# A change to a kernel

A Trainium2 kernel in raw Bass. Each change is traced through the code before it is run; then its result is given, and at the end why.

## The inputs

From the reference program:

~~~python
D_MODEL = 1024
BATCH = 1
SEQ = 256
DEPTH = 1
D_MIX = D_MODEL
C_CONV = D_MIX // 4
C_POOL = D_MIX // 4
C_ATTN = D_MIX - C_CONV - C_POOL
DIFF_HEADS = 4
DIFF_HEAD_DIM = C_ATTN // (2 * DIFF_HEADS)
CONV_WIDTH = 31
POOL_WINDOWS = (2, 4, 8, 16)
POOL_GROUP = C_POOL // len(POOL_WINDOWS)
N_IN = 2 * C_CONV + C_POOL + 3 * C_ATTN
N_EXPERT_GROUPS = 4
EXPERTS_PER_GROUP = 4
N_EXPERTS = N_EXPERT_GROUPS * EXPERTS_PER_GROUP
D_EXPERT = D_MODEL // 4
MOE_TOP_K = 2
ATTN_BLOCK = 128
NORM_EPS = 1e-6
DEPTH_2 = 2
HEAD_DIM = 64
A_Q_HEADS = 8
A_KV_HEADS = 2
WINDOW = 128
B_HEADS = 8
WIN_ROWS = 8
WIN_COLS = 16
QCOLS = 16
KCOLS = QCOLS + WIN_COLS
C_Q_HEADS = 8
C_KV_HEADS = 2
A_Q = A_Q_HEADS * HEAD_DIM
A_KV = A_KV_HEADS * HEAD_DIM
B_W = B_HEADS * HEAD_DIM
C_Q = C_Q_HEADS * HEAD_DIM
C_KV = C_KV_HEADS * HEAD_DIM
BRANCH_WIDTH = A_Q
N_BRANCH = 3
IN_SIZES = (A_Q, A_KV, A_KV, B_W, B_W, B_W, C_Q, C_KV, C_KV, N_BRANCH * D_MODEL)
D_FF = 2816
META = 16
BLOCK = 128
def setup_inputs(seed=0):
    out = dict(first_inputs(seed))
    for name, value in second_inputs(seed + 1).items():
        if name != "x":
            out[name + "_2"] = value
    return out
def setup_inputs(seed=0):
    import zlib
    import numpy as np
    out = dict(_drawn_inputs(seed))
    spreads = {}
    factors = {'conv_b': 3.695,
     'conv_ln_g': 4.726,
     'conv_ln_b': 7.047,
     'conv_pw_b': 3.74,
     'pool_scale': 3.844,
     'q_norm_g': 4.844,
     'k_norm_g': 4.341,
     'router_g_b': 8.0,
     'router_e_b': 8.0,
     'ffn1_norm_2': 6.122,
     'mix_norm_2': 8.0,
     'sink_a_2': 8.0,
     'rpb_b_2': 6.469,
     'qnorm_c_2': 8.0,
     'knorm_c_2': 8.0,
     'ffn2_norm_2': 6.295,
     'final_norm_2': 2.726}
    for name, (base, spread) in spreads.items():
        noise = np.random.default_rng([zlib.crc32(name.encode()), seed]).standard_normal(out[name].shape)
        drawn = base * np.exp(spread * noise) if base else spread * noise
        out[name] = __import__('jax').numpy.asarray(drawn.astype(out[name].dtype))
    for name, factor in factors.items():
        out[name] = (out[name] * factor).astype(out[name].dtype)
    return out
~~~

## The kernel

This version passes the check below. Parts that the changes do not touch are left out, as marked.

~~~python
from contextlib import ExitStack
import numpy as np
import concourse.bass as bass
from concourse import mybir
F32 = mybir.dt.float32
F32R = mybir.dt.float32r
I32 = mybir.dt.int32
ALU = mybir.AluOpType
ACT = mybir.ActivationFunctionType
AX = mybir.AxisListType
P = 128
D = 1024
KD = D // P
# ... lines 14 to 30 left out
RING = 4
AHEAD = 3
# ... lines 33 to 41 left out
STREAM = CHUNKS + AHEAD
# ... lines 43 to 63 left out
QKV_EVENT_LIST = [e for t in range(QKV_T) for e in QKV_EVENTS.get(t, [])]
# ... lines 65 to 75 left out
B1_EVENTS = [("router", 0), ("gates_turn", 0)] + [("gates_cast", e) for e in range(8)]
# ... lines 77 to 79 left out
PAIRS = 12
# ... lines 81 to 130 left out
def build(nc, stream, xT, cols, mats, b1mats, rpbz, u_rows, out):
    with ExitStack() as ctx:
# ... lines 133 to 157 left out
        PS = ctx.enter_context(nc.psum_tensor("PS", [P, 8, 512], F32))
# ... lines 159 to 213 left out
        hi_done, lo_done = sem("hi_done"), sem("lo_done")
        chunk_used = sem("chunk_used")
        out_free = sem("out_free")
# ... lines 217 to 259 left out
        out1_even = sem("out1_even")
# ... lines 261 to 298 left out
        def pair_hi(act, l, p):
            act.wait_ge(pv_out, l * PAIRS + p + 1)
# ... lines 301 to 307 left out
        def sig(act, ob, l, k, nt):
            j = BRANCH_ORDER[k][1] * KD + BRANCH_ORDER[k][0]
            act.wait_ge(out_free, ob + (FFN_UP + KD + QKV_T + j + 1))
# ... lines 311 to 321 left out
        def pair_lo(dve, l, p):
            dve.wait_ge(o_hi_done, l * PAIRS + p + 1)
# ... lines 324 to 391 left out
        def _(act):
            def split_hi(n, slot):
                if isinstance(n, int):
                    act.wait_ge(raw_landed[slot], 16 * (n // RING + 1))
                    if n >= RING:
                        act.wait_ge(chunk_used, n - RING + 1)
                else:
                    act.wait_ge(raw_landed[slot], 4 * n + (16 - 4 * slot))
                    act.wait_ge(chunk_used, n - (RING - 1))
                act.activation(w_hi[:, slot, :], raw[:, slot, :], ACT.Copy).then_inc(hi_done, 1)
            def norm_hi(v, m, o, n_tok=L):
                act.wait_ge(out_free, o + 1)
# ... lines 404 to 406 left out
            def ffn_up(c0, slot0, o, tiles, n_tok, one_split=False):
# ... lines 408 to 411 left out
                def turn(c, o, f, first):
                    for s in range(4):
                        if not (first and s < 3 and one_split):
                            split_hi(c + (s + AHEAD), (slot0 + s + AHEAD) % RING)
# ... lines 416 to 419 left out
                        if s % 2 == 1 and not (first and s == 1 and one_split):
                            act.wait_ge(out_free, o + s)
# ... lines 422 to 429 left out
            def down(c0, slot0, o, kt, v, beside=None):
                for c in range(kt * KD // BLK):
                    split_hi(c0 + (c + AHEAD), (slot0 + c + AHEAD) % RING)
# ... lines 433 to 472 left out
            def exp1(hd):
                for m in range(2):
                    for qt in range(2):
                        k, e = (qt + 1) * P, 2 * m + qt
                        act.wait_ge(logits1_ready, 4 * hd + e + 1)
                        act.activation(B1S(hd, m, qt, k), B1S(hd, m, qt, k), ACT.Exp, scale=-1.0, bias=b1c(hd, e),
                                       accum_out=b1c(hd, 4 + e)).then_inc(exp1_done, 1)
            def probs1_out(hd):
                act.wait_ge(turned1_done, hd + 1)
                act.activation(probs1(hd), PS[:, pair_bank(hd, 1), 0:3 * P], ACT.Copy).then_inc(probs1_copied, 1)
# ... lines 483 to 514 left out
                    act.activation(Y[:, i, :], YC[:, i, :], ACT.Silu, scale=col[:, C_LNG + i:C_LNG + i + 1],
                                   bias=col[:, C_LNB + i:C_LNB + i + 1]).then_inc(conv_act, 1)
            def conv_mix_hi():
                act.wait_ge(misc_out, MISC_AT["pointwise"] + 1)
                for i in range(2):
                    act.activation(a_hi[:, i, 0:SEQ], PS[:, misc_bank("pointwise"), i * SEQ:(i + 1) * SEQ], ACT.Identity,
                                   bias=col[:, C_PWB + i:C_PWB + i + 1]).then_inc(conv_hi, 1)
            def pool_mix_hi():
                act.wait_ge(pool_out, 1)
                for i in range(2):
                    act.activation(a_hi[:, 2 + i, 0:SEQ], pool_acc(i), ACT.Copy,
                                   scale=col[:, C_PS + i:C_PS + i + 1]).then_inc(pool_hi, 1)
            def h_square(m):
                act.wait_ge(out_free, m + 1)
                act.activation(squares[:, m, :], h[:, m, 0:SEQ], ACT.Square).then_inc(h_squared, 1)
            for c in range(IN1 + OUT1):
                if 0 < c <= IN1 and IN1_ORDER[c - 1][0] in "qk":
                    head_tile(c - 1)
                if c == 1:
                    half_split_hi(2, 0)
                    half_split_hi(2, 1)
                    for m in range(KD // 2 + 1, KD):
                        square_in(m)
                    split_hi(AHEAD, AHEAD)
                if c == 6:
                    act.wait_ge(lam_exp, 1)
                    act.activation(lam_e, lam_sum, ACT.Exp).then_inc(lam_exp, 1)
# ... lines 542 to 549 stand in the diff
                if c == 10:
                    probs1_out(1)
                    o_square(0)
                    conv_gates(1)
                if c == 11:
                    o_square(1)
                if c == 13:
                    conv_out()
                if c == 14:
                    head_mix_hi(0)
                    head_mix_hi(1)
                    conv_square()
                if c == 16:
                    conv_silu()
# ... lines 564 to 578 stand in the diff
                    head_mix_hi(2)
                    head_mix_hi(3)
                if c == 0:
                    continue
                if c < IN1 + OUT1 - 4:
                    split_hi(c + AHEAD, (c + AHEAD) % RING)
                    continue
                j = c - (IN1 + OUT1 - 4)
                norm_hi(1, 2 * j, 2 * j)
                h_square(2 * j)
                if j < 3:
                    split_hi(c + AHEAD, (c + AHEAD) % RING)
                norm_hi(1, 2 * j + 1, 2 * j + 1)
                h_square(2 * j + 1)
            for n in (IN1 + OUT1 + 2, IN1 + OUT1 + 3):
                split_hi(n, n % RING)
            act.activation(gate_sel, col[0:48, C_SEL:C_SEL + 16], ACT.Copy)
            act.activation(router_cols(420, 1), zero, ACT.Exp)
            act.wait_ge(rstd_spread, 1)
            act.activation(rstd[:, 0:SEQ], PS[:, 7, 0:SEQ], ACT.Copy).then_inc(rstd_done, 1)
            act.wait_ge(router_centred, 1)
            act.activation(router_cols(196, 8), router_cols(196, 8), ACT.Exp).then_inc(router_exp, 1)
            act.wait_ge(router_centred, 2)
            act.activation(router_cols(204, 10), router_cols(204, 10), ACT.Exp).then_inc(router_exp, 1)
            split_hi(IN1 + OUT1 + 4, (IN1 + OUT1 + 4) % RING)
            act.wait_ge(out_free, OUT1 + 1)
            act.activation(S_sb[:, 0, 0, 0:SEQ], S_sb[:, 0, 0, 0:SEQ], ACT.Silu).then_inc(act_done, 1)
            act.wait_ge(aux_out, B1E["gates_turn", 0] + 1)
            act.activation(gates_T, PS[0:48, 5, 0:SEQ], ACT.Copy).then_inc(gates_hi, 1)
            split_hi(IN1 + OUT1 + 5, (IN1 + OUT1 + 5) % RING)
# ... lines 609 to 622 left out
            def final_gain(m):
                act.wait_ge(out_free, OUTS - KD + m + 1)
# ... lines 625 to 630 left out
            for l in range(LAYERS):
                nt, units = tokens(l), meta_units(l)
                cb = l * LAYER_C + B1_CHUNKS
                ob = l * LAYER_O + B1_OUTS
                sl, bk = B2S, 0
                ffn_up(cb, sl, ob, FT, L)
                down(cb + FFN_UP, (sl + FFN_UP) % RING, ob + FFN_UP, FT, l * 3 + 3)
                c, o = FFN_C, FFN_UP + KD
                def swap(k):
                    act.wait_ge(out_free, ob + (o + QKV_AT[SWAP_SOURCE[k]] + 1))
# ... lines 641 to 643 left out
                for t, (kind, i) in enumerate(QKV_ORDER):
                    split_hi(cb + (c + t + AHEAD), (sl + c + t + AHEAD) % RING)
                    if kind in ("kC", "qC"):
                        e = 0 if kind == "kC" else 1 + i
                        act.wait_ge(out_free, ob + (o + t + 1))
# ... lines 649 to 656 left out
                def exp_tile(p, b, qt):
                    i = 4 * (p % 2) + 2 * b + qt
                    tile = S4[:, p % 2, b, qt, 0:L]
                    act.wait_ge(logits_ready, l * 48 + 4 * p + 2 * b + qt + 1)
                    act.activation(tile, tile, ACT.Exp, scale=-1.0, bias=minp[:, i:i + 1],
                                   accum_out=sump[:, i:i + 1]).then_inc(exp_done, nexp.up())
                def turned0(p):
                    act.wait_ge(turned0_out, l * PAIRS + p + 1)
# ... lines 665 to 673 left out
                        act.activation(summ[:, 1:2], minm[:, 0:1], ACT.Exp,
                                       bias=col[:, bass.ds(l * 9 + (C_SINK + 8), 1)]).then_inc(m_exp_done, 1)
                def m_turned(m):
                    act.wait_ge(m_turned_out, l * 3 + m + 1)
                    if m == 1:
                        act.activation(PTm[MV:MV + META, 0:192], PS[0:META, 6, 0:192], ACT.Copy).then_inc(m_probsT, 2)
                        return
                    act.activation(PTm, PS[:, 6, 0:256], ACT.Copy).then_inc(m_probsT, 1)
                    act.activation(PTm2[MV:MV + META, :], PS[0:META, 6, 256:384], ACT.Copy).then_inc(m_probsT, 1)
                def load_bias(p):
                    for b in range(2):
                        src = bass.AP(rpbz.tensor, l * (8 * 512 * P) + (2 * (p - 4) + b) * (512 * P), [[512, P], [256, 2], [1, 256]])
                        act.dma_start(biasB[:, b, :, 0:SEQ], src).then_inc(bias_landed[b], 16)
                def meta_queries(m):
                    if m == 2:
                        act.wait_ge(roped, l * 10 + 10)
                    act.activation(q_meta[:, m // 2, :].rearrange("p (t i) -> p t i", t=4),
                                   qk[:, (R_QA, None, R_QC)[m]:(R_QA, None, R_QC)[m] + 4, SEQ:L], ACT.Copy).then_inc(q_meta_done, 1)
                act.wait_ge(roped, l * 10 + 5)
                if units:
                    meta_queries(0)
                for s in range(PAIRS + 1):
                    if s - 2 in units:
                        m_turned(units[s - 2])
                    if s == 7 and units:
                        meta_queries(2)
                    if s - 3 in units:
# ... lines 701 to 715 stand in the diff
                            act.activation(snkp[:, i:i + 2], minp[:, i:i + 2], ACT.Exp,
                                           bias=col[:, bass.ds(l * 9 + (C_SINK + s + 4 * b), 1)]).then_inc(exp_done, nexp.up())
                    if 3 <= s < 7:
                        load_bias(s + 1)
                    if s - 1 in units:
                        m_exp(units[s - 1])
                    for j in (2 * s, 2 * s + 1):
                        split_hi(cb + (c + j + AHEAD), (sl + c + j + AHEAD) % RING)
                assert nexp.n == 56
                for k in range(4):
                    sig(act, ob, l, k, nt)
                c, o = c + GATE_T, o + GATE_T
                done = 4
                def mixed_hi(m):
                    act.wait_ge(mixed_ready, l * KD + m + 1)
                    act.activation(a_hi[:, 12 + m, 0:nt], S_sb[:, m % 2, 0, 0:nt], ACT.Copy).then_inc(mix_hi_done, 1)
                for s in range(BRANCH_C):
                    if s == 1:
                        pair_hi(act, l, PAIRS - 1)
                    split_hi(cb + (c + s + AHEAD), (sl + c + s + AHEAD) % RING)
                    while done < min(24, 2 * s + 6):
                        sig(act, ob, l, done, nt)
                        done += 1
                    for u in (2 * s - 2, 2 * s - 1):
                        if u > 0 and BRANCH_ORDER[u][1] == 2:
                            mixed_hi(BRANCH_ORDER[u][0])
                mixed_hi(KD - 1)
                c, o = c + BRANCH_C, o + 3 * KD
                for m in range(OUT_C):
                    split_hi(cb + (c + m + AHEAD), (sl + c + m + AHEAD) % RING)
                    norm_hi(l * 3 + 4, m, ob + (o + m), nt)
                c, o = c + OUT_C, o + KD
                ffn_up(cb + c, (sl + c) % RING, ob + o, FT, nt)
                down(cb + (c + FFN_UP), (sl + c + FFN_UP) % RING, ob + (o + FFN_UP), FT, l * 3 + 5 if l < LAYERS - 1 else None,
# ... lines 750 to 753 left out
        def _(pe):
# ... lines 755 to 774 left out
            def chunk8(n, slot, o, bk, n_tok, xh, xl, ready=None, lag=4, within=None):
                pe.wait_ge(lo_done, n + 1)
                if not isinstance(o, int) or o >= lag:
                    pe.wait_ge(out_free, o - (lag - 1))
# ... lines 779 to 807 left out
            def down(cb, slot0, ob, bk0, kt, n_tok, abase, beside=None):
                blk = 0
                for m in range(KD):
                    for k in range(kt):
# ... lines 812 to 814 left out
                        if k == 0:
                            pe.wait_ge(out_free, ob + (m - 3))
# ... lines 817 to 969 left out
            def beside_in(c):
# ... lines 971 to 983 left out
                if c == 8:
                    turn1(0)
                if c == 9:
                    pv1(0)
                    turn1(1)
                if c == 10:
                    pv1(1)
                if c == 12:
                    conv()
                if c == 13:
                    o_turn(0)
                    o_turn(1)
                    conv_mean()
                if c == 14:
                    conv_var()
                    head_sums(1)
                if c == 15:
                    conv_spread()
                    head_spread(2)
                if c == 16:
                    head_spread(3)
                    values_turn(1)
                    scores1(2)
                if c == 17:
                    pointwise()
                    scores1(3)
                if c == 18:
# ... lines 1011 to 1018 stand in the diff
            for _ in range(7):
                pe.matmul(PS[:, 7, 0:SEQ], S_f[:, 0:P], S_f[:, P:P + SEQ], start=True, stop=True)
            for c in range(IN1):
                in_chunk(c)
                beside_in(c)
            def mix_ready(kt):
                if kt < 2:
                    pe.wait_ge(conv_lo, kt + 1)
                elif kt < 4:
                    pe.wait_ge(pool_lo, kt - 1)
                else:
                    pe.wait_ge(head_lo, kt - 3)
            for i in range(2):
                pe.wait_ge(in_free[i], IN1 // 2)
            for x, kt in enumerate(KEYS_A):
                n = IN1 + x
                pe.wait_ge(lo_done, n + 1)
                mix_ready(kt)
                for m in (2, 3, 6, 7, 0, 4, 1, 5):
                    if x == 0 and m < 2:
                        pe.wait_ge(misc_free[m], len(MISC) // 2)
                    mm = pe_out1(n, m, m, kt, x == 0 and m < 4, False)
                mm.then_inc(chunk_used, 1)
                beside_in(n)
            def router(k):
                pe.wait_ge(out_free, k + 1)
                for u in range(2):
# ... lines 1046 to 1051 stand in the diff
                    mm = pe_out1(n, 4 * m + x, 2 * j + m, KEYS_B[x], False, x == 3)
                if xs[-1] == 3:
                    if m == 0:
                        mm.then_inc(out1_even, 1)
                    else:
                        mm.then_inc(chunk_used, 1)
            for j in range(2):
                pe.wait_ge(lo_done, IN1 + 4 + j + 1)
                for x in (0, 1):
                    if j == 0:
                        mix_ready(KEYS_B[x])
                for m in range(2):
                    out1_part(j, m, (0, 1))
                if j == 0:
                    o_turn(2)
                    o_turn(3)
            for x in (2, 3):
                mix_ready(KEYS_B[x])
            for j in range(KD // 2):
                if j >= 2:
# ... lines 1072 to 1079 stand in the diff
                b = aux_begin()
                pe.wait_ge(squares_summed, 2)
                for u in range(2):
                    pe.matmul(PS[:, b, 64 + 2 * u:66 + 2 * u], acc[:, u * P:(u + 1) * P], ones[:, 0:2], start=False, stop=False,
                              skip_group_check=True)
                pe.wait_ge(h_squared, KD)
                for u in range(2):
                    mm = pe.matmul(PS[:, b, 64 + 2 * u:66 + 2 * u], squares[:, KD - 1, u * P:(u + 1) * P], ones[:, 0:2],
                                   start=False, stop=True, skip_group_check=True)
                aux_end(mm)
            def beside_first_turn(s):
                if s == 1:
                    pe.wait_ge(rs_ready, 1)
                    for u in range(2):
                        mm = pe.matmul(PS[:, 7, u * P:(u + 1) * P], router_cols(402 + u, 1).to_broadcast([P, P]), ident,
                                       start=True, stop=True, skip_group_check=True)
                    mm.then_inc(rstd_spread, 1)
                if s == 3:
                    b = aux_begin()
                    pe.wait_ge(gates_ready, 1)
                    for u in range(2):
                        mm = pe.transpose(PS[0:48, b, u * P:(u + 1) * P], router_cols(272 + 64 * u, 48), ident)
                    aux_end(mm)
            def gates_cast(half):
                if half == 0:
                    pe.wait_ge(aux_free, B1E["gates_turn", 0] + 1)
# ... lines 1106 to 1122 left out
            for l in range(LAYERS):
                nt, units = tokens(l), meta_units(l)
                cb = l * LAYER_C + B1_CHUNKS
                ob = l * LAYER_O + B1_OUTS
                sl, bk = B2S, B2B
                ab = l * (2 * FT) + MOE_T
                ffn_up(cb, sl, ob, bk, FT, L, l * 3 + 2)
                down(cb + FFN_UP, (sl + FFN_UP) % RING, ob + FFN_UP, (bk + FFN_UP) % 4, FT, L, ab)
                c, o = FFN_C, FFN_UP + KD
                nv = 0
                for t, (kind, i) in enumerate(QKV_ORDER):
                    chunk8(cb + (c + t), (sl + c + t) % RING, ob + (o + t), (bk + o + t) % 4, nt if kind[0] == "q" else L, x_hi, x_lo,
                           (x_lo_done, (l * 3 + 3) * KD) if t == 0 else None)
                    for what, i in QKV_EVENTS.get(t, []):
                        if what == "stat":
                            stat(l * 3 + 3)
                            continue
                        b = aux_begin()
                        if what == "v":
                            pe.wait_ge(out_free, ob + (o + QKV_AT["v", i] + 1))
# ... lines 1143 to 1159 left out
                pe.wait_ge(out_free, ob + (o - 2))
# ... lines 1161 to 1179 left out
                def turn1(p):
                    pe.wait_ge(probs_ready, l * 24 + 2 * p + 2)
                    pe.wait_ge(probsT_act, l * PAIRS + p + 1)
# ... lines 1183 to 1186 left out
                    if p > 0:
                        pe.wait_ge(o_lo_done, l * PAIRS + p)
# ... lines 1189 to 1191 left out
                def pv(p):
                    typ, t, _, _ = pair_tiles(p)
                    pe.wait_ge(probsT_dve, l * (2 * PAIRS) + 2 * p + 2)
# ... lines 1195 to 1204 left out
                def m_scores(m):
                    for b in range(2):
                        r = 64 * b
                        if m != 1:
                            mm = pe.matmul(PS[r:r + 64, 6, 0:L], q_meta[r:r + 64, m // 2, :],
                                           qk[r:r + 64, (R_KA, None, R_KC)[m], :], start=True, stop=True)
                            continue
# ... lines 1212 to 1241 left out
                def gate(j):
                    chunk8(cb + (c + j), (sl + c + j) % RING, ob + (o + j), j % 2, nt, x_hi, x_lo, lag=2)
                for s in range(PAIRS):
                    if units.get(s) in (0, 2):
                        pe.wait_ge(q_meta_done, l * 2 + units[s] // 2 + 1)
# ... lines 1247 to 1250 left out
                    else:
                        if s - 1 in units:
                            pe.wait_ge(m_logits_ready, l * 3 + units[s - 1] + 1)
                        if s - 2 in units:
                            pe.wait_ge(m_probsT, l * 6 + 2 * units[s - 2] + 2)
                        if s - 3 in units:
                            pe.wait_ge(m_lo_done, l * 3 + units[s - 3] + 1)
# ... lines 1258 to 1261 left out
                        if s - 1 in units:
                            pe.wait_ge(m_probs_ready, l * 3 + units[s - 1] + 1)
                        pv(s - 1)
                    if s in units:
                        m_scores(units[s])
                    if s - 1 in units:
                        m_turn(units[s - 1])
                    if s - 2 in units:
                        m_pv(units[s - 2])
                turn0(PAIRS - 1)
                c, o = c + GATE_T, o + GATE_T
                pe.wait_ge(logits_ready, l * 48 + 48)
                for u, (m, n) in enumerate(BRANCH_ORDER):
                    s = u // 2
                    if u == 2:
                        turn1(PAIRS - 1)
                    if u == 3:
                        pv(PAIRS - 1)
                    if u % 2 == 0:
                        pe.wait_ge(lo_done, cb + (c + s + 1))
                    pe.wait_ge(out_free, ob + (o + u - 3))
                    if m == 0:
                        pe.wait_ge(o_lo_done, l * PAIRS + 4 * n + 4)
                        if units:
                            pe.wait_ge(m_lo_done, l * 3 + n + 1)
                    for k in range(4):
                        mm = product(PS[:, (bk + o + u) % 4, 0:nt], (sl + c + s) % RING, 4 * (u % 2) + k,
# ... lines 1289 to 1292 left out
                for m in range(OUT_C):
                    chunk8(cb + (c + m), (sl + c + m) % RING, ob + (o + m), (bk + o + m) % 4, nt,
                           a_hi[:, 12:20, :], a_lo[:, 12:20, :], (mix_lo_done, l * KD) if m == 0 else None)
                c, o = c + OUT_C, o + KD
                ffn_up(cb + c, (sl + c) % RING, ob + o, (bk + o) % 4, FT, nt, l * 3 + 4)
                down(cb + (c + FFN_UP), (sl + c + FFN_UP) % RING, ob + (o + FFN_UP), (bk + o + FFN_UP) % 4, FT, nt, ab + FT)
# ... lines 1299 to 1306 left out
            pe.wait_ge(out_free, OUTS - 3)
# ... lines 1308 to 1321 left out
        def _(dve):
# ... lines 1323 to 1327 left out
            def split_lo(n, slot):
                dve.wait_ge(hi_done, n + 1)
                dve.tensor_tensor(w_lo[:, slot, :], raw[:, slot, :], w_hi[:, slot, :].bitcast(F32),
                                  ALU.subtract).then_inc(lo_done, 1)
# ... lines 1332 to 1358 left out
            def residual(v, m, o, bk, coef, n_tok):
                dve.scalar_tensor_tensor(h[:, m, 0:n_tok], PS[:, bk, 0:n_tok], coef, h[:, m, 0:n_tok],
                                         ALU.mult, ALU.add).then_inc(out_free, 1)
                if v is not None:
                    dve.wait_ge(out_free, o + 1)
                    norm_lo(v, m)
            ff = Count()
            def ffn_up(cb, slot0, ob, bk0, tiles, n_tok, v=None, experts=None, one_split=False, beside=None):
# ... lines 1367 to 1370 left out
                def turn(c, o, i, first):
                    f = i * 2
                    for s in range(4):
                        if not (first and s < 3 and one_split):
                            split_lo(c + (s + AHEAD), (slot0 + s + AHEAD) % RING)
# ... lines 1376 to 1384 left out
                        if s % 2 == 0:
                            if first and s == 0 and experts == 0:
                                dve.wait_ge(rstd_done, 2)
                            dve.tensor_tensor(S_sb[:, b, 0, 0:n_tok], ps, rstd[:, 0:n_tok], ALU.mult).then_inc(out_free, 1)
                            if first and s == 0 and beside is not None:
                                beside()
                            continue
                        scale = rstd[:, 0:n_tok] if experts is None else gates_bc[:, bass.ds(i + experts, 1), :]
                        up = S_sb[:, b, 1:2, 0:n_tok]
                        if experts is None:
                            dve.tensor_tensor(S_sb[:, b, 1, 0:n_tok], ps, scale, ALU.mult).then_inc(out_free, 1)
                        else:
                            dve.tensor_tensor(up, PS[:, (bk0 + s) % 4:(bk0 + s) % 4 + 1, 0:n_tok], scale, ALU.mult).then_inc(out_free, 1)
                        dve.wait_ge(out_free, o + (s + 1))
# ... lines 1399 to 1410 left out
            def down(cb, slot0, ob, bk0, kt, coef, v, n_tok, beside=None):
                for c in range(kt * KD // BLK):
                    split_lo(cb + (c + AHEAD), (slot0 + c + AHEAD) % RING)
# ... lines 1414 to 1442 left out
            for n in range(1, AHEAD):
# ... lines 1444 to 1505 left out
            def mix_probs(hd):
                dve.wait_ge(exp1_done, 4 * (hd + 1))
                step(dve.reciprocal(b1c(hd, 8, 4), b1c(hd, 4, 4)))
                step(dve.tensor_scalar(b1c(hd, 10, 2), b1c(hd, 10, 2), lam, None, ALU.mult))
                for qt in range(2):
                    k = (qt + 1) * P
                    step(dve.tensor_scalar(B1S(hd, 1, qt, k), B1S(hd, 1, qt, k), b1c(hd, 10 + qt), None, ALU.mult))
                for qt in range(2):
                    k = (qt + 1) * P
                    dve.scalar_tensor_tensor(B1S(hd, 0, qt, k), B1S(hd, 0, qt, k), b1c(hd, 8 + qt), B1S(hd, 1, qt, k),
                                             ALU.mult, ALU.subtract).then_inc(probs1_mixed, 1)
# ... lines 1517 to 1570 left out
            def out1_tile(m):
                if m % 2 == 0:
                    dve.wait_ge(out1_even, m // 2 + 1)
                else:
                    dve.wait_ge(chunk_used, IN1 + 4 + m // 2 + 1)
                dve.scalar_tensor_tensor(h[:, m, 0:SEQ], out1_acc(m), 1.0, h[:, m, 0:SEQ], ALU.mult, ALU.add).then_inc(out_free, 1)
                dve.wait_ge(out_free, m + 1)
            for c in range(IN1 + OUT1):
                if 0 < c <= IN1:
                    kind, i = IN1_ORDER[c - 1]
                    if kind == "v":
                        in_tile(c - 1, v_stage[:, i % 2, :])
                    if kind == "a":
                        in_tile(c - 1, qk[:, 10 + i, 0:SEQ])
                    if kind == "g":
                        in_tile(c - 1, qk[:, 12 + i, 0:SEQ])
                    if kind == "p":
                        dve.wait_ge(conv_input, 2)
                        in_tile(c - 1, UP[:, i, 16:L])
                if c == 3:
                    first_mean_square()
                if c == 5:
                    head_roots(0)
                if c == 6:
                    head_scale(0)
                    head_scale(1)
                    dve.wait_ge(lam_exp, 2)
                    step(dve.tensor_tensor(lam, lam_e[:, 0:1], lam_e[:, 1:2], ALU.subtract))
# ... lines 1599 to 1606 stand in the diff
                if c == 12:
                    o_norms(0)
                if c == 14:
                    head_mix_lo(0)
                    head_mix_lo(1)
                    conv_centre()
                if c == 15:
                    conv_roots()
                    head_roots(1)
                if c == 16:
                    conv_scale()
                    head_scale(2)
# ... lines 1619 to 1626 stand in the diff
                    mix_probs(3)
                if c == 21:
                    pool_mix_lo()
                    o_norms(1)
                if c == 22:
                    head_mix_lo(2)
                    head_mix_lo(3)
                if c < IN1 + OUT1 - 4:
                    split_lo(c + AHEAD, (c + AHEAD) % RING)
                    continue
                j = c - (IN1 + OUT1 - 4)
# ... lines 1638 to 1646 stand in the diff
            LG = router_cols(0, 40).rearrange("p (r x) -> p r x", r=10)
            LGt = router_cols(0, 40).rearrange("p (t r x) -> p t r x", t=2, r=5)
            o1, o2, rest = (router_cols(40 + 40 * i, 40).rearrange("p (r x) -> p r x", r=10) for i in range(3))
            o1t = router_cols(40, 40).rearrange("p (t r x) -> p t r x", t=2, r=5)
            m1, m2, first = router_cols(160, 10), router_cols(170, 10), router_cols(180, 10)
            g_exp = router_cols(196, 8).rearrange("p (t x) -> p t x", t=2)
            diff = router_cols(204, 10)
            gp, den, w2 = router_cols(214, 2), router_cols(216, 10), router_cols(226, 10)
            gates = router_cols(236, 32).rearrange("p (t r x) -> p t r x", t=2, r=4)
            gates2 = router_cols(272, 128).rearrange("p (t y e) -> p t y e", t=2, y=2)
            ms_t, rs_t, t0_t, t1_t = (router_cols(400 + 2 * i, 2) for i in range(4))
            rank = col[:, C_FIRST:C_FIRST + 4].unsqueeze(1).to_broadcast([P, 10, 4])
            step(dve.memset(router_cols(272, 128), 0.0))
            b = aux_bank()
            step(dve.tensor_scalar(ms_t.unsqueeze(2), PS[:, b, 64:68].rearrange("p (u x) -> p u x", u=2)[:, :, 0:1], 1.0 / D, EPS,
                                   ALU.mult, ALU.add))
            inverse_root(ms_t, rs_t, rs_ready, 1, t0_t, t1_t)
            dve.wait_ge(rs_ready, 1)
            step(dve.scalar_tensor_tensor(router_cols(0, 20), PS[:, b, 0:20], rs_t[:, 0:1], col[:, C_RB:C_RB + 20], ALU.mult, ALU.add))
            dve.scalar_tensor_tensor(router_cols(20, 20), PS[:, b, 32:52], rs_t[:, 1:2], col[:, C_RB:C_RB + 20], ALU.mult, ALU.add)\
               .then_inc(aux_free, ax.up())
            split_lo(IN1 + OUT1 + 3, (IN1 + OUT1 + 3) % RING)
            dve.wait_ge(aux_free, ax.now)
            def first_max(src, top, onehot):
                step(dve.tensor_reduce(top, src, AX.X, ALU.max))
                step(dve.tensor_tensor(onehot, src, top.unsqueeze(2).to_broadcast([P, 10, 4]), ALU.is_equal))
                step(dve.tensor_tensor(onehot, onehot, rank, ALU.mult))
# ... lines 1674 to 1679 left out
            def router_gates():
# ... lines 1681 to 1700 left out
                split_lo(IN1 + OUT1 + 4, (IN1 + OUT1 + 4) % RING)
# ... lines 1702 to 1705 left out
                split_lo(IN1 + OUT1 + 5, (IN1 + OUT1 + 5) % RING)
# ... lines 1707 to 1721 left out
            for l in range(LAYERS):
                nt, units = tokens(l), meta_units(l)
                cb = l * LAYER_C + B1_CHUNKS
                ob = l * LAYER_O + B1_OUTS
                sl, bk = B2S, B2B
                ffn_up(cb, sl, ob, bk, FT, L, l * 3 + 2)
                down(cb + FFN_UP, (sl + FFN_UP) % RING, ob + FFN_UP, (bk + FFN_UP) % 4, FT, 0.5, l * 3 + 3, L)
# ... lines 1729 to 1734 left out
                for t, (kind, i) in enumerate(QKV_ORDER):
                    split_lo(cb + (c + t + AHEAD), (sl + c + t + AHEAD) % RING)
# ... lines 1737 to 1743 left out
                    if kind == "qB":
                        dve.scalar_tensor_tensor(dst, ps, 0.125, rstd[:, 0:n], ALU.mult, ALU.mult).then_inc(out_free, 1)
                    elif kind == "v":
                        step(dve.tensor_tensor(dst, ps, rstd[:, 0:n], ALU.mult))
                        dve.tensor_copy(vstage[i % 2][:, L:VS].rearrange("p (r k) -> p r k", r=2),
                                        dst[:, SEQ:L].unsqueeze(1).to_broadcast([P, 2, META])).then_inc(out_free, 1)
                    else:
                        dve.tensor_tensor(dst, ps, rstd[:, 0:n], ALU.mult).then_inc(out_free, 1)
                    for k in ROPE_AT.get(t, []):
# ... lines 1753 to 1760 left out
                    for what, i in QKV_EVENTS.get(t, []):
                        if what == "stat":
                            continue
# ... lines 1764 to 1804 left out
                def m_logits(m):
                    dve.wait_ge(m_scores_out, l * 3 + m + 1)
                    dve.tensor_copy(small[0:1, 92:93], small[0:1, 93:94])
                    if m != 1:
                        dve.tensor_tensor_reduce(Sm[:, 0:L], PS[:, 6, 0:L],
                                                 zero.to_broadcast([P, L]) if m else mat[:, M_MA + 2 * L:M_MA + 3 * L],
                                                 -0.125, 3.0e38 if m else small[:, 76:77], ALU.add, ALU.min,
                                                 minm[:, 0:1]).then_inc(m_logits_ready, 1)
                        return
                    for b in range(2):
                        r = 32 * b
                        step(dve.tensor_reduce(minm[r:r + META, :], PS[r:r + META, 6, 0:64].rearrange("p (t k) -> p t k", t=4),
                                               AX.X, ALU.max))
                    for b in range(2):
                        r = 32 * b
                        ins = dve.tensor_tensor(Sm[r:r + META, 0:64].rearrange("p (t k) -> p t k", t=4),
                                                PS[r:r + META, 6, 0:64].rearrange("p (t k) -> p t k", t=4),
                                                minm[r:r + META, :].unsqueeze(2).to_broadcast([META, 4, META]), ALU.subtract)
                        if b == 0:
                            step(ins)
                        else:
                            ins.then_inc(m_logits_ready, 1)
                def rden_pair(p):
                    i = 4 * (p % 2)
                    nexp.up(6 if p < 4 else 4)
                    dve.wait_ge(exp_done, l * 56 + nexp.n)
                    total = sump
                    if p < 4:
                        total = snkp
                        step(dve.tensor_tensor(snkp[:, i:i + 4], sump[:, i:i + 4], snkp[:, i:i + 4], ALU.add))
                    dve.reciprocal(denp[:, i:i + 4], total[:, i:i + 4]).then_inc(rden_ready, 1)
                def m_rden(m):
                    dve.wait_ge(m_exp_done, l * 4 + (2, 3, 4)[m])
                    if m == 0:
                        step(dve.tensor_tensor(summ[:, 0:1], summ[:, 0:1], summ[:, 1:2], ALU.add))
                    if m == 1:
                        step(dve.tensor_reduce(summ[0:48, :], Sm[0:48, 0:64].rearrange("p (t k) -> p t k", t=4), AX.X, ALU.add))
                        dve.reciprocal(denm[0:48, :], summ[0:48, :]).then_inc(m_rden_ready, 1)
                    else:
                        dve.reciprocal(denm[:, 0:1], summ[:, 0:1]).then_inc(m_rden_ready, 1)
                def turned1(p):
                    dve.wait_ge(turned1_out, l * PAIRS + p + 1)
                    dve.tensor_copy(PT_b[1], PS[:, 6, 0:512]).then_inc(probsT_dve, 1)
                    dve.tensor_copy(PT2[0:MV, 0:SEQ], PS[0:MV, 7, 0:SEQ]).then_inc(probsT_dve, 1)
                def gate_out(j):
                    dve.wait_ge(chunk_used, cb + (c + j + 1))
                    if j == 10:
                        dve.wait_ge(roped, l * ROPES + 5)
# ... lines 1853 to 1860 stand in the diff
                    if s < PAIRS:
                        logits_pair(s, 0)
                    if s >= 2:
                        pair_lo(dve, l, s - 2)
                    if s < PAIRS:
                        logits_pair(s, 1)
                    if s == PAIRS:
# ... lines 1868 to 1882 stand in the diff
                    dve.wait_ge(mix_hi_done, l * KD + m + 1)
                    dve.tensor_tensor(a_lo[:, 12 + m, 0:nt], S_sb[:, m % 2, 0, 0:nt], a_hi[:, 12 + m, 0:nt].bitcast(F32),
                                      ALU.subtract).then_inc(mix_lo_done, 1)
                for s in range(BRANCH_C):
                    if s == 1:
                        turned1(PAIRS - 1)
                        split_lo(cb + (c + AHEAD), (sl + c + AHEAD) % RING)
                        pair_lo(dve, l, PAIRS - 1)
                    if s > 0:
                        split_lo(cb + (c + s + AHEAD), (sl + c + s + AHEAD) % RING)
                    dve.wait_ge(chunk_used, cb + (c + s + 1))
                    for u in (2 * s, 2 * s + 1):
                        m, n = BRANCH_ORDER[u]
                        dve.wait_ge(gate_sig, l * 24 + u + 1)
                        if n == 0 and m >= 2:
                            dve.wait_ge(mix_lo_done, l * KD + m - 1)
                        dve.tensor_tensor(S_sb[:, m % 2, n, 0:nt], PS[:, (bk + o + u) % 4, 0:nt], G[:, n * KD + m, 0:nt],
                                          ALU.mult).then_inc(out_free, 1)
                        if n == 2 and m > 0:
                            mixed_lo(m - 1)
                mixed_lo(KD - 1)
                c, o = c + BRANCH_C, o + 3 * KD
                for m in range(OUT_C):
                    dve.wait_ge(chunk_used, cb + (c + m + 1))
                    residual(None, m, ob + (o + m), (bk + o + m) % 4, 1.0, nt)
                    split_lo(cb + (c + m + AHEAD), (sl + c + m + AHEAD) % RING)
                    norm_lo(l * 3 + 4, m, nt)
                c, o = c + OUT_C, o + KD
                ffn_up(cb + c, (sl + c) % RING, ob + o, (bk + o) % 4, FT, nt, l * 3 + 4)
                down(cb + (c + FFN_UP), (sl + c + FFN_UP) % RING, ob + (o + FFN_UP), (bk + o + FFN_UP) % 4, FT, 0.5,
# ... lines 1913 to 1931 left out
        def _(pool):
# ... lines 1933 to 1936 left out
            def sum_squares(o, n=KD):
                for m in range(n):
                    if o is not None:
                        pool.wait_ge(out_free, o + (m + 1))
                    if m == 0:
                        step(pool.tensor_tensor(acc, h[:, 0, :], h[:, 0, :], ALU.mult))
                        continue
# ... lines 1944 to 1951 left out
            for m in range(KD // 2):
                if m % 2 == 0:
                    pool.wait_ge(h_landed[m // 2], 16)
                if m == 0:
                    step(pool.tensor_tensor(acc, h[:, 0, :], h[:, 0, :], ALU.mult))
                    continue
# ... lines 1958 to 1997 left out
            for l in range(LAYERS):
                nt, units = tokens(l), meta_units(l)
# ... lines 2000 to 2011 left out
                for s in range(PAIRS):
                    if s - 1 in units:
                        m = units[s - 1]
# ... lines 2015 to 2021 left out
                    pool.wait_ge(rden_ready, l * PAIRS + s + 1)
# ... lines 2023 to 2032 left out
                for m in range(KD):
                    total = S_sb[:, m % 2, 0, 0:nt]
                    for n in (1, 2):
                        pool.wait_ge(out_free, ro + (BRANCH_AT[m, n] + 1))
# ... lines 2037 to 2211 left out
~~~

## The check

Each version is built for the chip and then run in the instruction-level simulator with its race detector on. The run must end, and the outputs must be finite and agree with the reference within bounds. A version can fail by a data race, a semaphore race, a deadlock, NaN or inf, wrong values, a read of memory that it has not written, or a refusal by the build. The simulator fills memory that was never written with NaN and refuses most reads of bytes that still belong to an earlier tile. The race detector takes semaphore waits and drains, with what follows from them, as order. Queue order serves between TensorE's matmuls and transposes, except in the row-tile case below; on another engine it does not order a compute instruction's write after an earlier compute instruction's read, whatever the distance. It also counts as data races, when nothing orders them, two engines on one PSUM bank and 32-partition quadrant, reads included; two matmuls from different row tiles of one tiling mode into one bank and quadrant; and two Pool instructions in which different Q7 cores both read or both write the same 16 partitions, the cores being counted from each operand's start partition. A wait on an engine's compute instruction covers its earlier compute instructions. Most reads of SBUF or PSUM bytes last written under another tensor's name are refused, padding included.

## Change 1, to the kernel above

~~~diff
--- before.py
+++ after.py
@@ -542,8 +542,12 @@
                 if c == 7:
                     values_out(0)
                     exp1(0)
-                if c == 8:
-                    exp1(1)
+                if c in (8, 18):
+                    if c == 18:
+                        conv_mix_hi()
+                    split_hi(c + AHEAD, (c + AHEAD) % RING)
+                    exp1(1 if c == 8 else 3)
+                    continue
                 if c == 9:
                     probs1_out(0)
                     conv_gates(0)
@@ -564,15 +568,12 @@
                 if c == 17:
                     values_out(1)
                     exp1(2)
-                if c == 18:
-                    conv_mix_hi()
-                    exp1(3)
                 if c == 19:
                     probs1_out(2)
                 if c == 20:
-                    probs1_out(3)
                     o_square(2)
                 if c == 21:
+                    probs1_out(3)
                     pool_mix_hi()
                     o_square(3)
                 if c == 22:
@@ -701,15 +702,13 @@
                         m_hi(act, l, units[s - 3])
                     if s >= 2:
                         pair_hi(act, l, s - 2)
-                    if s < PAIRS:
-                        exp_tile(s, 0, 0)
-                        exp_tile(s, 0, 1)
                     if s > 0:
                         turned0(s - 1)
                     if s == PAIRS:
                         break
-                    exp_tile(s, 1, 0)
-                    exp_tile(s, 1, 1)
+                    for b in range(2):
+                        for qt in range(2):
+                            exp_tile(s, b, qt)
                     if s < 4:
                         for b in range(2):
                             i = 4 * (s % 2) + 2 * b
@@ -1011,8 +1010,8 @@
                     turn1(2)
                 if c == 19:
                     pv1(2)
+                if c == 20:
                     turn1(3)
-                if c == 20:
                     pool_mix()
                     pv1(3)
             pe.wait_ge(warm_ready, 1)
@@ -1046,6 +1045,7 @@
                     pe.matmul(PS[:, 4, 32 * u:32 * u + 20], h[:, k, u * P:(u + 1) * P], router_w[:, k, :],
                               start=(k == 0 and u == 0), stop=(k == KD - 1), skip_group_check=True)
             pe.wait_ge(router_w_ready, 1)
+            ROUTER_AT = {(2, 0): (0, 1), (2, 1): (2,), (3, 0): (3, 4), (3, 1): (5,)}
             def out1_part(j, m, xs):
                 n = IN1 + 4 + j
                 for x in xs:
@@ -1072,8 +1072,8 @@
                     pe.wait_ge(lo_done, IN1 + 4 + j + 1)
                 for m in range(2):
                     out1_part(j, m, (2, 3) if j < 2 else (0, 1, 2, 3))
-                    if j > 0:
-                        router(2 * j + m - 2)
+                    for k in ROUTER_AT.get((j, m), ()):
+                        router(k)
             def router_end():
                 router(KD - 2)
                 router(KD - 1)
@@ -1599,8 +1599,8 @@
                     step(dve.tensor_scalar(lam, lam, LAM_INIT, None, ALU.add))
                 if c == 7:
                     logits(0)
+                    mix_probs(0)
                 if c == 8:
-                    mix_probs(0)
                     logits(1)
                 if c == 9:
                     mix_probs(1)
@@ -1619,8 +1619,8 @@
                     head_scale(3)
                 if c == 17:
                     logits(2)
+                    mix_probs(2)
                 if c == 18:
-                    mix_probs(2)
                     logits(3)
                     conv_mix_lo()
                 if c == 19:
@@ -1638,9 +1638,11 @@
                 out1_tile(2 * j)
                 if j > 0:
                     norm_lo(1, 2 * j - 1)
-                if j < 3:
+                if j == 2:
                     split_lo(c + AHEAD, (c + AHEAD) % RING)
                 out1_tile(2 * j + 1)
+                if j < 2:
+                    split_lo(c + AHEAD, (c + AHEAD) % RING)
                 norm_lo(1, 2 * j)
             norm_lo(1, KD - 1)
             split_lo(IN1 + OUT1 + 2, (IN1 + OUT1 + 2) % RING)
@@ -1853,8 +1855,10 @@
                     if j == 15:
                         dve.wait_ge(roped, l * ROPES + ROPES)
                     dve.tensor_tensor(G[:, j, 0:nt], PS[:, j % 2, 0:nt], rstd[:, 0:nt], ALU.mult).then_inc(out_free, 1)
+                def part_lo(j):
+                    split_lo(cb + (c + j + AHEAD), (sl + c + j + AHEAD) % RING)
                 for s in range(PAIRS + 1):
-                    if s - 1 in units:
+                    if s > 1 and s - 1 in units:
                         m_logits(units[s - 1])
                     if s - 3 in units:
                         m_lo(dve, l, units[s - 3])
@@ -1868,15 +1872,21 @@
                         break
                     if s == 0:
                         rden_pair(0)
-                    split_lo(cb + (c + 2 * s + AHEAD), (sl + c + 2 * s + AHEAD) % RING)
+                        part_lo(0)
+                        gate_out(0)
+                        gate_out(1)
+                        if 0 in units:
+                            m_logits(units[0])
+                        continue
+                    if s == 1:
+                        part_lo(1)
+                    rden_pair(s)
                     if s - 1 in units:
                         m_rden(units[s - 1])
-                    if s > 0:
-                        rden_pair(s)
                     gate_out(2 * s)
-                    if s > 0:
-                        turned1(s - 1)
-                    split_lo(cb + (c + 2 * s + 1 + AHEAD), (sl + c + 2 * s + 1 + AHEAD) % RING)
+                    turned1(s - 1)
+                    part_lo(2 * s)
+                    part_lo(2 * s + 1)
                     gate_out(2 * s + 1)
                 c, o = c + GATE_T, o + GATE_T
                 def mixed_lo(m):
~~~

### Trace

1. Hunks in order.
- ACT first phase: at c = 8 and 18, `split_hi` precedes `exp1`, then `continue`. Touches w_hi, `hi_done`, `exp1_done`.
- ACT: `probs1_out(3)` moves from c = 20 to 21. Touches `turned1_done`, `probs1_copied`, `pair_bank(3, 1)`.
- ACT pair loop: `turned0(s - 1)` now precedes all four `exp_tile` calls. Touches S4, sump, `exp_done`, `turned0_out`.
- PE: `turn1(3)` moves from c = 19 to 20.
- PE: `ROUTER_AT` delays router products 0 to 5 in PS bank 4, guarded by `out_free`.
- DVE: `mix_probs(0)` moves to c = 7 and `mix_probs(2)` to c = 17.
- DVE out1: for j < 2, `split_lo` follows `out1_tile(2j + 1)`.
- DVE pair loop: `m_logits(units[0])` at the end of s = 0; `rden_pair` before `m_rden`; splits regrouped through `part_lo`.

2. Does the `continue` drop work? N_IN = 512 + 256 + 1536 = 2304, so 18 input chunks of 128 columns; OUT1 is 8, matching the four KEYS_A chunks and four further ones. The limit `IN1 + OUT1 - 4` is 22. At c = 8 and 18 the old path also ended in `split_hi(c + AHEAD)` and `continue`. The later `if c ==` blocks name other values, and `head_tile(c - 1)` stands earlier. Nothing is dropped or doubled.

3. Can the earlier split block `exp1`? At c = 8 `split_hi(11)` waits `chunk_used >= 8`, chunk 7. PE uses chunk 7 before `beside_in(8)`, whose `turn1(0)` needs head 0 only. At c = 18 `split_hi(21)` needs chunk 17; `conv_mix_hi` has already waited for `pointwise`, which follows that chunk. No cycle: splits 11 and 21 keep their places in the `hi_done` order.

4. Is `mix_probs(0)` early enough to starve itself? DVE at c = 7 runs `logits(0)`, then waits `exp1_done >= 4`. ACT gives that at c = 7 after `values_out(0)`, and `exp1(0)` waits on `logits1_ready`, already given. `lam` is finished at c = 6 through stepped instructions ending `LAM_INIT`. Before it, DVE has split low parts through chunk 9, so PE can run chunk 7. At c = 17 `exp1(2)` sits at ACT c = 17 after `values_out(1)`, fed by PE's `values_turn(1)` at 16; low parts reach chunk 19. Against the old sequence only a split and a possible `in_tile` change places with each mix; `logits(1)` and `logits(3)` still follow. No cycle appears.

5. `turn1(3)` and `probs1_out(3)`. PE at c = 20 now issues `turn1(3)`, `pool_mix()`, `pv1(3)`, the same relative order. `turn1(3)` needs `mix_probs(3)`, DVE c = 19, which needs `exp1(3)`, ACT c = 18. ACT at c = 20 does `o_square(2)` and `split_hi(23)`, needing chunk 19 (`chunk_used >= 20`), before `beside_in(20)`. At c = 21 ACT waits `turned1_done >= 4`, then copies, then `pool_mix_hi`, then `o_square(3)`: PE produces these in that order. DVE at 21 waits behind ACT, and PE's chunk 20 needs the low part split at DVE c = 17 and, through `mix_ready`, a `conv_lo` from DVE c = 18. No deadlock.

6. One order is lost: `o_square(2)` used to follow `probs1_out(3)`, hence `turn1(3)`. Could `turn1(3)` now write the bank that `o_square(2)` reads? `probs1_out` reads the turned probabilities of head 3 from `pair_bank(3, 1)`. The bank of head 2's output and the definition of `pair_bank` are left out. Heads overlap in neighbouring pairs (`pv1(2)` beside work on head 3), which suggests separate banks; no printed line shows a clash. This remains a small unknown.

7. Router products. Sequence: (2,0) gives 0, 1; (2,1) gives 2; (3,0) gives 3, 4; (3,1) gives 5; `router_end` gives 6, 7. Each runs once, `start` only for k = 0, u = 0 first in bank 4, as before. Product 4 at (3,0) needs `out_free >= 5`, from `out1_tile(4)`, which waits `out1_even >= 3`, raised at (2,0). Product 5 needs `chunk_used` 25, raised at (2,1). Both precede, so PE never waits on its own later work.

8. DVE splits in out1. j = 0: `out1_tile(1)` needs chunk 22 used, then `split_lo(25)`. PE at j = 3 waits for low part 25; chunk 22 finishes at j = 0, so no cycle. Low part 24 is split at c = 21 for j = 2. ACT makes `split_hi(25)` after tile 0, before `norm_hi(1, 1)`, with `chunk_used >= 22`. j = 1 splits 26 and j = 2 splits 27 between the tiles; order 25, 26, 27, 28 matches `lo_done`. `norm_lo(1, 2j)` comes later but no ACT step up to that point waits on it in the printed lines.

9. ACT pair loop. `turned0(s - 1)` waits for PE's turn of pair s - 1, which uses that pair's probabilities. Those come from the pool after `rden_ready >= s`, from DVE iteration s - 1, needing exps of pair s - 1 only. Nothing there needs `exp_tile(s, 0, *)`. The old code already put `turned0` before `exp_tile(s, 1, *)`, so `rden_pair(s)` gains no new dependency. At s = 12 `turned0(11)` still runs before `break`. Increments stay 4 per pair plus 2 for s < 4: 48 + 8 = 56. `load_bias` still follows all four waits on `logits_ready`, so its DMA cannot pass DVE's bias reads. The write of the turned copy still follows `pair_hi(s - 2)`, which waits `pv_out`.

10. DVE pair loop, s = 0: `rden_pair(0)`, `part_lo(0)`, `gate_out(0)`, `gate_out(1)`, then `m_logits(units[0])`. PE issues `m_scores(units[0])` at the end of its s = 0, after the gates. The low part of gate 1 was split during QKV. Before, `m_logits` was the first act of s = 1, so nothing DVE does is moved after it except `part_lo(1)`. `s > 1` prevents a second call. PE's bank 6 reuse at s = 1 still waits `m_logits_ready`.

11. Do gates receive low parts in time? gate(j) needs `part_lo(j - 3)`. s = 1: gate 3 needs part 0, done at s = 0. s = 2: gate 4 needs part 1, done at s = 1 before `rden_pair(1)`; gate 5 needs part 2. s = 11: gates 22, 23 need parts 19, 20, done at s = 9 and 10. Parts 0 to 23 each occur once, in order. From s = 1 on, part 2s + 1 now precedes `gate_out(2s + 1)`, as before; its `split_hi` needs gate 2s used, not 2s + 1. For part 1, `split_hi` at ACT s = 0 needs gate 0, already used.

12. Does `rden_pair` before `m_rden` trap anyone? The pool takes the meta unit before `rden_ready` of pair s, so it may hold at the meta wait while `rden_pair(s)` runs. DVE does not wait for the pool there: `m_rden` waits ACT's `m_exp`, after the exps of s. ACT reaches it once `turned0(s - 1)` is served; PE's wait on `m_probs_ready` stands directly before `pv(s - 1)`, and the old second pair of exps had the same dependence. `turned1(s - 1)` moves ahead of the split; PE's `turn1` needs `probsT_act` and `pair_lo(s - 2)`, both earlier. denp and denm are separate writes, with the dependent sums stepped. No cycle is shown.

13. No new operand or shape arises, so no build rule is touched. The changes preserve counts and order of every counter checked. The riskiest new overlap is `turn1(3)` against `o_square(2)`, resting on unseen bank placement; the riskiest visible wait, `rden_pair(s)` after `turned0(s - 1)`, closes on the pool needing only pair s - 1. The forecast is a pass, with a residual PSUM race as the leading alternative.

Verdict before the run: it passes the check (chance of passing: 85 in 100).

### Result

The version failed with a data race.

~~~text
PsumBankConflict: PSUM bank conflict (core 0): DVE READ(PS) and the earlier PE WRITE(PS) both use PSUM bank 2, partitions 0-31, and nothing orders them: the earlier instruction is PE instruction #773 and engine DVE is only synchronized with PE instructions through #754.
Prior Instruction I-3485 :  PE Matmult wait:S[lo_done]>=25 out=[dt.float32@PS_set+1280:[[4096, 128], [1, 256]]] in=[dt.float32r@a_hi_set+544:[[5984, 128], [1, 256]], dt.float32r@w_hi_set:[[4096, 128], [1, 128]]] start_tensor_calc=False stop_tensor_calc=False tile_size=(128, 128) tile_position=(0, 0) 
Current Instruction I-13137 : DVE TensorScalarPtr wait:S[out1_even]>=1 out=[dt.float32@h_set:[[2176, 128], [1, 256]]] in=[dt.float32@PS_set+1024:[[4096, 128], [1, 256]], 1, dt.float32@h_set:[[2176, 128], [1, 256]]] op0=AluOpType.mult reverse0=False op1=AluOpType.add reverse1=False apply_transpose=False is_tensor_scalar_addr=False is_scalar_tensor_tensor=True is_tensor_tensor_scan=False negate_second_output=False  update:S[out_free]++1
~~~

## Trying a fix

DVE reads `PS_set+1024` in `out1_tile(0)`, after `out1_even` reaches 1. The earlier PE write at `PS_set+1280` carries `lo_done>=25`, so its chunk is 24, j = 2; in the same bank 2 it is likely tile 4, since the layout is left out. The bank would then be (m + 2) % 4, shared by tiles t and t - 4. Before, `router(0)` at (1, 0) waited for `out_free` 1 before `out1_part` wrote tile 4. `ROUTER_AT` puts `router(0)` after `out1_part(2, 0, ...)`, so that order is lost; low part 24 is split before tile 0 is read. Tiles 5, 6, 7 still follow `router(1)`, `router(2)`, `router(3)`. A repair can put tile t's first matmul in `out1_part`, for t from 4 to 7, behind `out_free` t - 3. A direct wait keeps the delayed router schedule.

~~~diff
--- before.py
+++ after.py
@@ -1072,4 +1072,6 @@
                     pe.wait_ge(lo_done, IN1 + 4 + j + 1)
                 for m in range(2):
+                    if j >= 2:
+                        pe.wait_ge(out_free, 2 * j + m - 3)
                     out1_part(j, m, (2, 3) if j < 2 else (0, 1, 2, 3))
                     for k in ROUTER_AT.get((j, m), ()):
~~~

Tiles 4 to 7 now wait for `out_free` 1 to 4 in front of `out1_part`, so each write there follows the read of its bank partner. Tile 0's read needs only `out1_even` 1, raised at (0, 0), so no cycle arises; the other three waits repeat what routers 1 to 3 already give. No count changes. The remaining risk is a second fault hidden behind this one, in the unseen banks of `turn1(3)` and `o_square(2)` or in the reordered pair loop. A pass is likelier than not. Chance of passing: 80 in 100.

The patched version passed the check.

The run confirms that the patched version passes in the simulator; it was not run on a chip. The patch cures the fault: only the wait before tile 4 adds order. It gives up the overlap of tile 4's matmuls with tile 0's read and keeps the delayed products. Running `router(0)` before tile 4 would also serve. The try's bank formula, marked likely, guessed at left-out lines. No hunk was tested alone.

## Why change 1 failed

The deciding rule is in the check and the Trainium skill's PSUM page: a TensorE write and a VectorE read may not overlap in one bank and quadrant, even in disjoint columns. A chip overlapping them raises a collision and can return wrong data. Before the change, the `pe.wait_ge(out_free, k + 1)` of products 0 and 1 at j = 1 held PE until both tiles were read.

The trace in hindsight. Step 7 went wrong. It read `router`'s `out_free` wait only as something PE must not block on: "Both precede, so PE never waits on its own later work." It never asked which later PE write the displaced wait had been protecting, and named no bank but bank 4.

The printed code pointed to the sharing: eight tiles, `x == 0 and m < 4` as the start flag, and the order `(2, 3, 6, 7, 0, 4, 1, 5)`, each m before m + 4. That fits one bank start per pair of tiles. Listing the `out_free` count held before each part at j = 2 gives nothing for tile 4.

Step 1's "delays router products 0 to 5" is too wide: products 4 and 5 keep their old places, (3, 0) and (3, 1), and only 0 to 3 are delayed. Step 6's "One order is lost" is an undercount. Step 13's "preserve counts and order of every counter checked" speaks of the counters alone; it does not show that each wait still stands before the writes it guarded, so its forecast of a pass was wrong. Its leading risk, `turn1(3)` against `o_square(2)` from step 6, sits in lines the patched version keeps, so the simulator did not object to it there.

To carry over. When a change delays a block that contains a wait, list every later access on that engine, read or write, which the old wait ordered, and recompute the semaphore value held before each one. In PSUM, compare by bank and quadrant, since two engines in disjoint columns of one bank and quadrant still conflict when nothing orders them.
